# A change to a kernel

A Trainium2 kernel in raw Bass. Each change is traced through the code before it is run; then its result is given, and at the end why.

## The inputs

From the reference program:

~~~python
D_MODEL = 1024
BATCH = 1
SEQ = 256
DEPTH = 2
N_MEM = 256
HEAD_DIM = 64
ROT_DIM = HEAD_DIM // 4
ROPE_THETA = 500000.0
MEM_HEADS = 4
MEM_WIDTH = MEM_HEADS * HEAD_DIM
MIX_WIDTH = D_MODEL
PRIMARY_WIDTH = MIX_WIDTH - MEM_WIDTH
NSA_HEADS = PRIMARY_WIDTH // HEAD_DIM
NSA_KV_GROUPS = 3
NSA_GROUP_SIZE = NSA_HEADS // NSA_KV_GROUPS
NSA_KV_WIDTH = NSA_KV_GROUPS * HEAD_DIM
CMP_BLOCK = 32
CMP_STRIDE = 16
CMP_HIDDEN = 256
SEL_BLOCK = 64
SEL_TOPK = 16
WINDOW = 512
Q_BLOCK = 64
NSA_IN = PRIMARY_WIDTH + 6 * NSA_KV_WIDTH + 3 * NSA_HEADS + MEM_WIDTH
RWKV_HEADS = PRIMARY_WIDTH // HEAD_DIM
DECAY_LORA = 64
AAA_LORA = 64
GATE_LORA = 128
RWKV_SHIFT_W = 3 * PRIMARY_WIDTH + DECAY_LORA + AAA_LORA + GATE_LORA
RWKV_IN = RWKV_SHIFT_W + MEM_WIDTH
RWKV_GN_EPS = HEAD_DIM * 1e-5
FFN_HIDDEN = ((8 * D_MODEL + 3 * 256 - 1) // (3 * 256)) * 256
NORM_EPS = 1e-6
NEG = -1e30
FORCE = 1e6
kernel_name = 'hybrid_nsa_rwkv7_memory_trunk'
~~~

The reference program's inputs, by name, type and shape:

~~~text
x: float32 [1, 256, 1024]
mem: float32 [1, 256, 1024]
positions: int32 [1, 256]
mem_norm_g: float32 [1024]
w_mem_kv: float32 [1024, 512]
pre_mix_g: float32 [2, 1024]
post_mix_g: float32 [2, 1024]
pre_ffn_g: float32 [2, 1024]
post_ffn_g: float32 [2, 1024]
w_out: float32 [2, 1024, 1024]
w_ffn_in: float32 [2, 1024, 5632]
w_ffn_out: float32 [2, 2816, 1024]
nsa_w_in: float32 [1, 1024, 2212]
nsa_gate_b: float32 [1, 36]
nsa_cmp_pos_k: float32 [1, 32, 64]
nsa_cmp_pos_v: float32 [1, 32, 64]
nsa_cmp_k_w1: float32 [1, 2048, 256]
nsa_cmp_k_w2: float32 [1, 256, 64]
nsa_cmp_v_w1: float32 [1, 2048, 256]
nsa_cmp_v_w2: float32 [1, 256, 64]
rwkv_w_in: float32 [1, 1024, 2816]
rwkv_mu: float32 [1, 2560]
rwkv_w0: float32 [1, 768]
rwkv_w2: float32 [1, 64, 768]
rwkv_a0: float32 [1, 768]
rwkv_a2: float32 [1, 64, 768]
rwkv_g2: float32 [1, 128, 768]
rwkv_k_k: float32 [1, 768]
rwkv_k_a: float32 [1, 768]
rwkv_r_k: float32 [1, 12, 64]
rwkv_ln_g: float32 [1, 768]
rwkv_ln_b: float32 [1, 768]
~~~

## The kernel

This version passes the check below. Parts that the changes do not touch are left out, as marked.

~~~python
from contextlib import ExitStack
import numpy as np
import concourse.bass as bass
from concourse import mybir
ALU = mybir.AluOpType
ACT = mybir.ActivationFunctionType
AX = mybir.AxisListType
F32 = mybir.dt.float32
F32R = mybir.dt.float32r
I32 = mybir.dt.int32
P = 128
D = 1024
SEQ = 256
TT = SEQ // P
KD = D // P
# ... lines 16 to 40 left out
KF = FFN // P
# ... lines 42 to 60 left out
RAW, SPL = 6, 5
AHEAD = SPL - 3
SLOTS = 4
PIECE = 2048
def weight_pieces(w_mem_kv, nsa_w_in, w1k, w1v, w_out, w_ffn_in, w_ffn_out, rwkv_w_in):
# ... lines 66 to 69 left out
    for part in MEM_PARTS:
        out.append(kt_view(w_mem_kv)[:, part, :])
# ... lines 72 to 81 left out
    for layer in range(2):
        if layer == 1:
            start["rwkv"] = len(out)
# ... lines 85 to 90 left out
        for c in range(NFC):
            for part in range(2):
                out.append(kt_view(w_ffn_in[layer])[:, :, FFN * part + FC * c:FFN * part + FC * c + FC])
        start["down", layer] = len(out)
# ... lines 95 to 103 left out
def trunk(nc, x, mem, positions, mem_norm_g, w_mem_kv, pre_mix_g, post_mix_g, pre_ffn_g, post_ffn_g,
# ... lines 105 to 107 left out
    pieces, first = weight_pieces(w_mem_kv, nsa_w_in[0], nsa_cmp_k_w1[0], nsa_cmp_v_w1[0], w_out,
                                  w_ffn_in, w_ffn_out, rwkv_w_in[0])
    NPIECES = len(pieces)
    with ExitStack() as ctx:
# ... lines 112 to 123 left out
        w_lo = at(base[0], "w_lo", [P, RAW, PIECE], F32R)
        raw = put("w_raw", [P, RAW, PIECE])
        w_hi = put("w_hi", [P, SPL, PIECE], F32R)
        h = put("h", [P, TT, D])
        o_x = base[0]
        xx = put("x_hi_lo", [P, KD, 2, SEQ], F32R)
# ... lines 130 to 163 left out
        mh = at(o, "mem_hi", [P, KD, SEQ], F32R)
        ml = at(o + 8192, "mem_lo", [P, KD, SEQ], F32R)
# ... lines 166 to 263 left out
        landed = [sem(f"w_landed{i}") for i in range(RAW)]
        hi_done = sem("w_hi_done")
        lo_done = sem("w_lo_done")
# ... lines 267 to 322 left out
        def raw_view(i):
            src = pieces[i]
            return raw[:, i % RAW, 0:src.shape[1] * src.shape[2]].rearrange("p (k n) -> p k n", k=src.shape[1])
        def size(i):
            src = pieces[i]
            return src.shape[1] * src.shape[2]
        def kt_of(buf, i, k):
            src = pieces[i]
            n = src.shape[2]
            return buf[:, i % (RAW if buf is w_lo else SPL), k * n:(k + 1) * n]
        def tile_base(m, t):
            return 4 * (TT * m + t)
        land_value, count = [], [0] * RAW
        for i in range(NPIECES):
            count[i % RAW] += 16
            land_value.append(count[i % RAW])
        N_OUT, N_DOWN = KD // 2, KF // 2
# ... lines 340 to 342 left out
        DOWN_ORDER = by_tile_at_end(N_DOWN)
# ... lines 344 to 354 left out
        def up_bank(c, part):
            return 6 - 2 * part if c % 2 else 2 * part
# ... lines 357 to 366 left out
        def _(sp):
            def load_piece(i):
                if i >= RAW:
                    sp.wait_ge(used, i - RAW + 1)
                sp.dma_start(raw_view(i), pieces[i]).then_inc(landed[i % RAW], 16)
# ... lines 372 to 387 left out
        mem_units = [(f, t, "mem") for f in range(FT, KD) for t in range(TT)]
# ... lines 389 to 462 left out
        def _(pool):
# ... lines 464 to 473 left out
            link(pool.memset(posi[:], 0))
            pool.dma_start(posi[:, 0:TT], positions[0].rearrange("(t p) -> p t", p=P),
                           allow_slow_non_contiguous=True).then_inc(in_small, 16)
            for g in range(GROUPS):
                pool.dma_start(posi[g * NCMP:(g + 1) * NCMP, TT:TT + 1],
                               positions[:, CMP_BLOCK - 1:SEQ:CMP_STRIDE].rearrange("a n -> n a"),
                               allow_slow_non_contiguous=True).then_inc(in_small, 16)
            pool.dma_start(gateb[:], nsa_gate_b.to_broadcast([P, GATES])).then_inc(in_small, 16)
            for dst, src in ((w2k, nsa_cmp_k_w2), (w2v, nsa_cmp_v_w2)):
                pool.dma_start(dst[:], src[0].rearrange("(k p) n -> p k n", p=P)).then_inc(in_small, 16)
            for i in range(HALF):
                pool.memset(invf[:, :, i:i + 1], float(np.float32(ROPE_THETA) ** np.float32(-i / HALF))).then_inc(consts, 1)
            link(pool.memset(cmask[:], 0.0))
            pool.affine_select(cmask[:, P:], cmask[:, P:], [[-1, P]], ALU.is_ge, NEG, base=0,
                               channel_multiplier=1).then_inc(consts, 1)
            pool.wait_ge(consts, 4 + HALF)
            pool.tensor_copy(ident_r[:], ident[:])
            for b in range(2):
                pool.tensor_copy(cmask_r[:, b, :], cmask[:, P:])
            link(pool.memset(bcmask[:], 0.0))
            bc = bcmask[:].rearrange("p (t n) -> p t n", t=TT)
            pool.affine_select(bc, bc, [[P, TT], [-CMP_STRIDE, NCMP]], ALU.is_ge, NEG,
                               base=1 - CMP_BLOCK, channel_multiplier=1).then_inc(consts, 1)
            link(pool.memset(rowok[:], 1.0))
            pool.affine_select(rowok[:], rowok[:], [[P, TT]], ALU.is_ge, 0.0, base=1 - CMP_BLOCK,
                               channel_multiplier=1).then_inc(consts, 1)
            def load_gain(m):
                if m:
                    pool.wait_ge(p_tmp, 2 * TT * m)
                g = (post_mix_g, post_ffn_g)[m % 2]
                pool.dma_start(gain[:], g[m // 2:m // 2 + 1, :].to_broadcast([P, D])).then_inc(in_gain, 16)
            link(pool.memset(bones[:], 1.0))
            v = bones[:].rearrange("p (b c) -> p b c", c=HD)
            link(pool.affine_select(v, v, [[-HD, 2], [0, HD]], ALU.is_ge, 0.0, base=0, channel_multiplier=1))
            pool.affine_select(v, v, [[HD, 2], [0, HD]], ALU.is_ge, 0.0, base=HD - 1, channel_multiplier=-1).then_inc(consts, 1)
            pool.memset(cst[:, 2:3], 1.0).then_inc(consts, 1)
            load_gain(0)
            pool.wait_ge(in_small, 16 * 7)
            link(pool.tensor_copy(posf[:], posi[:]))
            shape = [P, 3, 2, HALF]
            for c in range(3):
                ins = pool.tensor_scalar(ang[:, c], invf[:], posf[:, c:c + 1], None, ALU.mult)
            link(ins)
            pool.tensor_scalar(turns[:, :, 0, :], ang[:, :, 0, :], 1.0 / (2 * np.pi), None, ALU.mult)
            link(pool.tensor_scalar(turns[:, :, 1, :], ang[:, :, 1, :], 1.0 / (2 * np.pi), 0.25, ALU.mult, ALU.add))
            link(pool.tensor_scalar(turns[:], turns[:], MAGIC, None, ALU.add))
            link(pool.tensor_scalar(turns[:], turns[:], -MAGIC, None, ALU.add))
            for part in TURN:
                link(pool.tensor_scalar(trig[:], turns[:], -float(part), None, ALU.mult))
                link(pool.tensor_tensor(ang[:], trig[:], ang[:], ALU.add))
            link(pool.tensor_scalar(ang[:, :, 1, :], ang[:, :, 1, :], float(np.pi / 2), None, ALU.add))
            PI = float(np.nextafter(np.float32(np.pi), np.float32(0)))
            pool.tensor_scalar(ang[:], ang[:], PI, -PI, ALU.min, ALU.max).then_inc(trig_r, 1)
            pool.wait_ge(tok_evA, 3)
            pool.wait_ge(tok_evD, 3)
            for t in range(TT):
# ... lines 530 to 535 stand in the diff
                for t in range(TT):
                    for c in range(2):
                        pool.tensor_copy(dup[:, t, 6 + 3 * b:9 + 3 * b, HD * c:HD * c + HD],
                                         pr[:, t, col:col + KVW].rearrange("p (j d) -> p j d", d=HD)).then_inc(dup_k, 1)
            keys_twice(0)
            pool.wait_ge(kp_f, 2)
            pool.memset(sc[:], 0.0).then_inc(cmp_set, 1)
            pool.wait_ge(cmp_set, 1)
            pool.wait_ge(c_kd, 1)
            for j in range(1, 3):
                link(pool.tensor_copy(vcs[CPAD * j:CPAD * j + NCMP], vcs[0:NCMP]))
            pool.tensor_copy(vcs[CPAD * 3:CPAD * 3 + NCMP], vcs[0:NCMP]).then_inc(cmp_set, 1)
            pool.wait_ge(cmp_set, 2)
            keys_twice(1)
            def scale_probs(layer):
                for i, unit in enumerate(UNITS[layer]):
                    u = UBASE[layer] + i
                    nbr, nk = branches(unit)
                    pool.wait_ge(a_coef, u + 1)
                    for e in range(2):
                        for b in range(nbr):
                            if (e, b) == (1, 1):
                                continue
                            v = SM[layer][u % SLOTS][:, e, b, 0:nk * P]
                            c = e * nbr + b
# ... lines 561 to 571 stand in the diff
                pool.memset(shb[i][:, :, 0:1], 0.0).then_inc(rwkv_ok, 1)
            pool.memset(cs[:, :, :, 0:1], 0.0).then_inc(rwkv_ok, 1)
            link(pool.memset(wide[:], 1.0))
            up = [[1, P]]
            m = [wide[:, i, :] for i in range(6)]
            for i in range(5):
                pool.affine_select(m[i], m[i], up, ALU.is_ge, 0.0, base=0 if i == 3 else -1, channel_multiplier=-1)
            link(pool.affine_select(m[5], m[5], [[-1, P]], ALU.is_ge, 0.0, base=-1, channel_multiplier=1))
            for i, n in ((0, SUB), (5, SUB), (4, BLK)):
                v = m[i].rearrange("p (b c) -> p b c", c=n)
                link(pool.affine_select(v, v, [[-n, P // n], [0, n]], ALU.is_ge, 0.0, base=0, channel_multiplier=1))
                link(pool.affine_select(v, v, [[n, P // n], [0, n]], ALU.is_ge, 0.0, base=n - 1, channel_multiplier=-1))
            link(pool.tensor_tensor(m[1], m[2], m[4], ALU.subtract))
            link(pool.tensor_tensor(m[4], m[4], m[0], ALU.subtract))
            for e in range(2):
                r = rows_of(e)
                pool.tensor_copy(tri[r, :, :], wide[r, :, CH * e:CH * e + CH]).then_inc(rwkv_ok, 1)
                pool.tensor_copy(id64[r, :], ident[r, CH * e:CH * e + CH]).then_inc(rwkv_ok, 1)
            scale_probs(1)
            for c in CHUNKS:
                pool.wait_ge(pv[c], step(DVE_STEPS, "Dt"))
                pool.tensor_tensor(tinv[:, c], x1[:, c, 0], spread(id64[:]), ALU.add).then_inc(pp[c], 1)
            for c in CHUNKS:
                pool.wait_ge(pa[c], step(ACT_STEPS, "A"))
                pool.tensor_tensor(off[:, c], x2[:, c, 0], spread(tri[:, 4, :]), ALU.mult).then_inc(pp[c], 1)
            for c in CHUNKS:
                pool.wait_ge(pp[c], step(POOL_STEPS, "H1"))
                pool.wait_ge(pm[c], step(PE_STEPS, "h2"))
# ... lines 600 to 605 stand in the diff
            link(pool.tensor_tensor(rT[:], rT[:], gT[:], ALU.mult))
# ... lines 607 to 612 stand in the diff
            def three(dst, ah, al, bh, bl, start, stop):
                pe.matmul(dst, ah, bh, start=start, stop=False)
                pe.matmul(dst, ah, bl, start=False, stop=False)
                return pe.matmul(dst, al, bh, start=False, stop=stop)
            def keep_busy(n):
                for _ in range(n):
                    pe.matmul(psum[:, 6, 0:P], ident[:], ident[:], start=True, stop=True)
            def gain_columns():
                pe.wait_ge(in_vecA, 16 * len(LOADS_A))
                pe.transpose(psum[:, 7, 0:NA], rowsA[:], ident[0:NA, 0:NA]).then_inc(vec_tp, 1)
            def input_turns(n):
                pe.wait_ge((in_mem, in_x)[n], 16)
                if n:
                    pe.wait_ge(n_lo, 4)
                src = (hn, h)[n]
                for b in range(KD // 2):
                    if n == 0 and b == KD // 4:
                        gain_columns()
                    for j in range(2):
                        k = 2 * b + j
                        for t in range(TT):
                            ins = pe.transpose(psum[:, b, j * SEQ + t * P:j * SEQ + (t + 1) * P],
                                               src[:, t, k * P:(k + 1) * P], ident[:])
                    ins.then_inc(n_tp, 1)
            def norm_tile(m, t):
                for half in range(2):
                    pe.wait_ge((q_scD, q_scA)[half], TT * m + t + 1)
                    for k in range(4 * half, 4 * half + 4):
                        ins = pe.transpose(quarter(m, t, k), hn[:, t, k * P:(k + 1) * P], ident[:])
                    ins.then_inc(j_tp, 1)
            def tok_strip(m, t, part, i):
                pe.wait_ge(lo_done, i + 1)
# ... lines 645 to 657 stand in the diff
                if kk % 2 == 0:
                    pe.wait_ge(n_lo, 4 * n + kk // 2 + 1)
            def memory_gemm():
                for part, ks in enumerate(MEM_PARTS):
                    if part == 2:
                        input_turns(1)
                    pe.wait_ge(lo_done, part + 1)
                    for t in range(TT):
                        for k in range(ks.start, ks.stop):
                            if t == 0:
                                normed(0, k)
                            ins = three(psum[:, GROUP_BANK[0] + t, :], mh[:, k, t * P:(t + 1) * P], ml[:, k, t * P:(t + 1) * P],
                                        kt_of(w_hi, part, k - ks.start), kt_of(w_lo, part, k - ks.start),
                                        start=k == 0, stop=k == KD - 1)
                        if part == 2 and t == 0:
                            ins.then_inc(tok_mm, 1)
                    ins.then_inc(used, 1)
            def token_gemm(p, ah, al, between={}):
                i0, dst = group(p)
                n = dst.shape[2]
                for hf in range(2):
                    pe.wait_ge(lo_done, i0 + hf + 1)
                    for t in range(TT):
                        if hf == 0 and p >= 2:
                            pe.wait_ge((tok_evA, tok_evD)[t], p if p == 5 else p - 1)
                        for k in range(4):
                            kk = 4 * hf + k
                            if p == 1 and t == 0:
                                normed(p, kk)
                            ins = three(psum[:, GROUP_BANK[p] + t, 0:n], ah[:, kk, t * P:(t + 1) * P],
                                        al[:, kk, t * P:(t + 1) * P], kt_of(w_hi, i0 + hf, k), kt_of(w_lo, i0 + hf, k),
                                        start=kk == 0, stop=kk == KD - 1)
                        if hf == 1 and t == 0:
                            ins.then_inc(tok_mm, 1)
                        if t == TT - 1:
                            ins.then_inc(used, 1)
                        if (hf, t) in between:
                            between[hf, t]()
            def turn(k):
                if 4 <= k < T_KW[0]:
                    pe.wait_ge((tp0A, tp0D)[k % 2], (k - 4) // 2 + 1)
                kind, n0, count = TURNS[k]
                for j in range(count):
                    n = n0 + j
                    for t in range(TT):
                        src = {"dup": lambda: dup[:, t, n, :], "q": lambda: pr[:, t, n * P:(n + 1) * P],
                               "mq": lambda: pr[:, t, O_MQ + n * P:O_MQ + (n + 1) * P],
                               "mk": lambda: mkv[:, t, n * P:(n + 1) * P]}[kind]()
                        ins = pe.transpose(psum[:, turn_at(k), j * SEQ + t * P:j * SEQ + (t + 1) * P], src, ident[:])
                ins.then_inc(tp0, 1)
            def cmp_gemm(kv):
                pe.wait_ge(kp_hi, kv + 1)
                pe.wait_ge(kp_lo, kv + 1)
                pe.wait_ge((tok_evA, tok_evD)[kv], 4)
                for hf in range(2):
                    i = first["cmp"] + 2 * kv + hf
                    pe.wait_ge(lo_done, i + 1)
                    for j in range(CJ // 2):
                        jj = CJ // 2 * hf + j
                        ins = three(psum[0:GROUPS * NCMP, 6 + kv, 0:CMP_HIDDEN], kph[kv][:, jj, :], kpl[kv][:, jj, :],
                                    kt_of(w_hi, i, j), kt_of(w_lo, i, j), start=jj == 0, stop=jj == CJ - 1)
# ... lines 719 to 855 left out
            def out_tile0(layer, j):
                if j == 0 and layer == 0:
                    pe.wait_ge(a_exp, N_UNITS - NMEM)
                full_gemm(first["out", layer], [(j, 0)], N_OUT, 2 * layer, xh, xl)
            def full_gemm(i0, order, n, m, ah, al, ready=None, base=0, n_ready=0):
                last = n - 1
                pairs = range(n) if m % 2 else OUT_PAIRS[m // 2]
                def half_piece(j, t, nh):
                    for k in range(2):
                        kk = 2 * pairs[j] + k
                        c = slice(512 * nh, 512 * nh + 512)
                        ins = three(psum[:, acc_bank(m, t) + nh, :], ah[:, kk, t * P:(t + 1) * P],
                                    al[:, kk, t * P:(t + 1) * P], kt_of(w_hi, i0 + j, k)[:, c],
                                    kt_of(w_lo, i0 + j, k)[:, c], start=j + k == 0,
# ... lines 870 to 872 left out
                for j, t in order:
                    if t and j in tail:
                        continue
                    if t == 0:
                        pe.wait_ge(lo_done, i0 + j + 1)
# ... lines 878 to 889 left out
                for j in tail:
                    if j == last and m < 3:
                        norm_tile(m, 0)
                    half_piece(j, 1, 1).then_inc(used, 1)
            def feature_strip(i, bank, between=None):
                pe.wait_ge(lo_done, i + 1)
                for j in range(2):
                    c = slice(P * j, P * j + P)
                    for k in range(KD):
                        ins = three(psum[:, bank, j * SEQ:(j + 1) * SEQ], kt_of(w_hi, i, k)[:, c], kt_of(w_lo, i, k)[:, c],
                                    xh[:, k, :], xl[:, k, :], start=k == 0, stop=k == KD - 1)
# ... lines 901 to 903 left out
            def wide_strip(i, bank):
                pe.wait_ge(lo_done, i + 1)
                cols = [slice(P * j, P * j + P) for j in range(2)]
                for k in range(KD):
                    for j in range(2):
                        pe.matmul(psum[:, bank + j, :], kt_of(w_hi, i, k)[:, cols[j]], xx[:, k, :, :].rearrange("p c n -> p (c n)"),
                                  start=k == 0, stop=False)
                    for j in range(2):
                        ins = pe.matmul(psum[:, bank + j, 0:SEQ], kt_of(w_lo, i, k)[:, cols[j]], xh[:, k, :],
                                        start=False, stop=k == KD - 1)
# ... lines 914 to 920 left out
            def ffn(layer):
                w0 = (NFC - 1) * layer
                tok_strips(2 * layer, first["up", layer])
                for c in range(1, NFC):
# ... lines 925 to 928 left out
                    for part in range(2):
                        if c == 1 and part == 1:
                            first_turns(layer)
                        wide_strip(first["up", layer] + 2 * c + part, up_bank(c, part))
                pe.wait_ge(up_mul, w0 + NFC - 2)
                full_gemm(first["down", layer], DOWN_ORDER, N_DOWN, 2 * layer + 1, hh, hl, up_lo, NFC * layer, NFC)
# ... lines 935 to 970 left out
            full_gemm(first["out", 0], [(j, 1) for j in range(N_OUT)], N_OUT, 0, xh, xl)
            ffn(0)
            def strip(q, between=None):
                if q >= 4:
                    pe.wait_ge(fm_out, q - 1)
                feature_strip(first["rwkv"] + q, 4 + q % 2, between)
# ... lines 977 to 997 left out
            tok_strips(1, first["rwkv"])
# ... lines 999 to 1177 left out
            def out_pieces(order):
                full_gemm(first["out", 1], order, N_OUT, 2, xh, xl)
# ... lines 1180 to 1196 left out
            def memory_rows(part, nh):
                kk = 2 * OUT_PAIRS[1][0] + part
                three(psum[:, acc_bank(2, 0) + nh, :], xh[:, kk, tile(0)], xl[:, kk, tile(0)],
                      kt_of(w_hi, first["out", 1], part)[:, HALVES[nh]], kt_of(w_lo, first["out", 1], part)[:, HALVES[nh]],
                      start=part == 0, stop=False)
            z_of_tokens(0)
            y_of_tokens(0).then_inc(k_z, 1)
            for c in range(NCH):
# ... lines 1205 to 1213 left out
                if c == NCH - 1:
                    pe.wait_ge(lo_done, first["out", 1] + 1)
# ... lines 1216 to 1242 left out
            out_pieces([(j, 1) for j in range(N_OUT)])
            ffn(1)
        @block.scalar
        def _(act):
            split = [0]
            def split_to(n):
                for i in range(split[0], min(n, NPIECES)):
                    act.wait_ge(landed[i % RAW], land_value[i])
                    if i >= SPL:
                        act.wait_ge(used, i - SPL + 1)
                    act.activation(w_hi[:, i % SPL, 0:size(i)], raw[:, i % RAW, 0:size(i)], ACT.Copy).then_inc(hi_done, 1)
                split[0] = max(split[0], min(n, NPIECES))
# ... lines 1255 to 1262 left out
            def norm_hi(n, pairs=range(KD // 2)):
# ... lines 1264 to 1339 left out
            def attention(layer):
                n = len(UNITS[layer])
                for s in range(n + LAG_V + 1):
# ... lines 1343 to 1353 left out
                    if layer == 0 and s in (n, n + 1):
                        split_to(first["out", 0] + N_OUT + s - n)
# ... lines 1356 to 1361 left out
            def post(m, t, last_piece):
# ... lines 1363 to 1367 left out
                else:
                    act.wait_ge(used, last_piece)
# ... lines 1370 to 1386 left out
            def tile_hi(m, t):
                n = TT * m + t
                for k in range(KD):
# ... lines 1390 to 1395 left out
            def tok_out(t):
                for q in range(2):
                    if t == 0:
                        act.wait_ge(f_mm, 2 + q + 1)
                    else:
                        act.wait_ge(used, first["rwkv"] + q + 1)
                    act.activation(tm[:, t, q, :], psum[:, turn_bank(1, t) + q, 0:FC], ACT.Copy).then_inc(f_ev, 1)
            def join(m, last_piece):
                for t in range(TT):
                    post(m, t, last_piece)
                    scale(m, t)
                    if t == 0:
                        split_to(last_piece + 2)
                        first_squares(m, 1)
                    tile_hi(m, t)
                if m == 1:
                    for t in range(TT):
                        tok_out(t)
                        split_to(last_piece + 4 + t)
                split_to(last_piece + 5)
            def ffn(layer):
# ... lines 1417 to 1432 left out
                for c in range(1, NFC):
                    i = i0 + 2 * c
                    split_to(i + 3 + AHEAD)
                    if c > 1:
                        act.wait_ge(up_mul, w0 + c - 1)
                    for part in range(2):
                        act.wait_ge(used, i + 1 + part)
                        bank = up_bank(c, part)
                        act.activation(side[:, part], psum[:, bank:bank + 2, SEQ:2 * SEQ], ACT.Copy).then_inc(up_side, 1)
                        if part == 0:
# ... lines 1443 to 1445 left out
                            split_to(i + 4 + AHEAD)
                hidden_hi(NFC - 1)
                load_sqrt()
                split_to(first["down", layer] + N_DOWN + 2)
# ... lines 1450 to 1473 left out
            for p in range(1, 5):
                i = group(p)[0]
                split_to(i + 3 + AHEAD)
# ... lines 1477 to 1484 left out
                split_to(i + 4 + AHEAD)
# ... lines 1486 to 1505 left out
            split_to(first["out", 0] + N_OUT + 1)
            join(0, first["out", 0] + N_OUT)
            ffn(0)
            join(1, first["down", 0] + N_DOWN)
            def strip_out(q):
                if q < 2:
                    act.wait_ge(f_tp, q + 1)
                else:
                    act.wait_ge(used, first["rwkv"] + q + 1)
# ... lines 1515 to 1531 left out
            for q in range(11):
                if q < 2:
                    split_to(first["rwkv"] + q + 3 + AHEAD)
                if q == MQ + 1:
                    exps(1, 0)
                if q == MQ + 2:
                    exps(1, 2)
                if q == MQ + 3:
                    probs_out(1, 0)
                strip_out(q)
                if q == MQ + 1:
                    exps(1, 1)
                if q == MQ + 2:
                    exps(1, 3)
                if q == 0:
                    act.wait_ge(shifted, 1)
                    act.activation(wg[0:LORA, 0, :], wg[0:LORA, 0, :], ACT.Tanh).then_inc(l_act, 1)
                if q == 1:
                    for j in range(FT // 2):
                        act.wait_ge(z_mm, j + 1)
                        for i in range(2):
                            f = 2 * j + i
                            ins = act.activation(lwT[:, f, :], psum[:, j, i * SEQ:(i + 1) * SEQ], ACT.Sigmoid, bias=col(B_W0, f))
                        ins.then_inc(z_ev, 1)
                    for j in range(FT // 2):
                        act.wait_ge(a_mm, j + 1)
                        for i in range(2):
                            f = 2 * j + i
                            ins = act.activation(aC[:, :, f, :], psum[:, (3, 6, 7)[j], i * SEQ:(i + 1) * SEQ].rearrange("p (c n) -> p c n", n=CH),
                                                 ACT.Sigmoid, bias=col(B_A0, f))
                        ins.then_inc(a_ev, 1)
                    act.activation(wg[:, 1, :], wg[:, 1, :], ACT.Sigmoid).then_inc(l_act, 1)
                if q == 3:
                    for j in range(FT // 2):
                        act.wait_ge(g_mm, j + 1)
                        act.activation(gT[:, 2 * j:2 * j + 2, :], psum[:, j, :].rearrange("p (j n) -> p j n", j=2), ACT.Copy).then_inc(g_ev, 1)
                    act.wait_ge(kk_ok, 1)
                    act.activation(eP_sq[:], kkT[:], ACT.Square).then_inc(sq_ok, 1)
                    act.wait_ge(a_ev, 3)
                    for f in range(FT):
                        ins = act.activation(vC[:, :, f, :], aC[:, :, f, :], ACT.Identity, bias=colM[:, 20 + f:21 + f], scale=col(B_KA, f))
                    ins.then_inc(l_act, 1)
                if 2 <= q < MQ - 1:
                    split_to(first["rwkv"] + q + 3 + AHEAD)
                if q == MQ:
                    split_to(first["rwkv"] + MQ + 2 + AHEAD)
                if q == 5:
                    act.wait_ge(ss_ev, 3)
                    act.activation(eP_sq[:], eP_sq[:], ACT.Ln).then_inc(s_act, 1)
                    act.wait_ge(s_act, 1)
                    act.activation(eP_sq[:], eP_sq[:], ACT.Exp, scale=-0.5).then_inc(ss_rt, 1)
                if q == 6:
                    act.wait_ge(cs_ok, 1)
                    act.activation(eP[:], cs[:], ACT.Exp, scale=-KAPPA).then_inc(ex_ok, 1)
                    act.activation(eN[:].rearrange("p f t n -> p (f t) n"),
                                   cs[:].rearrange("p f t n -> p (f t) n")[:, :, 1:], ACT.Exp, scale=KAPPA).then_inc(ex_ok, 1)
            probs_out(1, 2)
            act.wait_ge(used, first["rwkv"] + 11)
            act.wait_ge(a_pv, N_UNITS)
            act.activation(xh[:, FT:KD, :], psum[:, 7, :].rearrange("p (f n) -> p f n", n=SEQ), ACT.Copy).then_inc(a_hi, 1)
# ... lines 1592 to 1603 stand in the diff
            for c in CHUNKS:
                M(c, "j4")
                act.activation(tinv[:, c], six(2 * c + 1), ACT.Copy).then_inc(pa[c], 1)
            split_to(first["rwkv"] + 11 + 3 + AHEAD)
            for c in CHUNKS:
                M(c, "k16")
                act.activation(x1[:, c, 1], six(2 * c + 1), ACT.Copy).then_inc(pa[c], 1)
            for c in CHUNKS:
                M(c, "f16")
                act.activation(by_pair(x2[:, c, 1]), crossed((c, 0)), ACT.Copy).then_inc(pa[c], 1)
            def tok_copy(c, name, dst, i):
                M(c, name)
                act.activation(dst[:, c], six(2 * c + i), ACT.Copy).then_inc(pa[c], 1)
            def gn_square(c):
                act.wait_ge(gn_sub, c + 1)
                if c:
                    act.wait_ge(gn_var, c)
                act.activation(x2[:, 1, 1], yc[:, c % 2], ACT.Square).then_inc(gn_sq, 1)
            def gn_root(c):
                act.wait_ge(gn_var, c + 1)
                v = gst[1][:, c % 2, :]
                act.activation(v, v, ACT.Sqrt, bias=cst[:, 1:2], scale=1.0 / HD).then_inc(gn_rt, 1)
            def high(c):
                act.wait_ge(y_fin_ok, c + 1)
                act.activation(xh[:, 0:FT, tok(c)], x2[:, 2 + c % 2, 1], ACT.Copy).then_inc(y_hi, 1)
            for c in range(NCH):
                tok_copy(c, "v", vC, 1)
            act.activation(root_of_eps[:], cst[:, 0:1], ACT.Sqrt)
            for c in range(NCH - 1):
                tok_copy(c, "b", aC, 0)
                tok_copy(c, "k", kC, 1)
            for c in range(NCH):
                act.wait_ge(k_z, c + 1)
                act.activation(by_pair(zt[:]), crossed(z_at(c)), ACT.Copy).then_inc(k_zs, 1)
                if c == NCH - 1:
                    high(0)
                if c:
                    gn_square(c - 1)
                act.wait_ge(k_u, c + 1)
                act.activation(x2[:, 0, 1], six(U_BANK), ACT.Copy).then_inc(k_us, 1)
                if c:
                    gn_root(c - 1)
            high(1)
            gn_square(NCH - 1)
            gn_root(NCH - 1)
            high(2)
            high(3)
            split_to(first["out", 1] + N_OUT + 1)
            join(2, first["out", 1] + N_OUT)
            ffn(1)
            for t in range(TT):
                if t:
                    first_squares(3, t)
                post(3, t, first["down", 1] + N_DOWN)
        @block.vector
        def _(dve):
# ... lines 1660 to 1664 left out
            split = [0]
            def split_to(n):
                for i in range(split[0], min(n, NPIECES)):
                    dve.wait_ge(hi_done, i + 1)
                    dve.tensor_tensor(w_lo[:, i % RAW, 0:size(i)], raw[:, i % RAW, 0:size(i)], w_hi[:, i % SPL, 0:size(i)],
                                      ALU.subtract).then_inc(lo_done, 1)
                split[0] = max(split[0], min(n, NPIECES))
# ... lines 1672 to 1679 left out
            def norm_lo(n, pairs=range(KD // 2)):
                dl, dh = (ml, mh) if n == 0 else (xl, xh)
                for b in pairs:
                    dve.wait_ge(n_hi, 4 * n + b + 1)
                    for j in range(2):
                        k = 2 * b + j
                        c = NORM_COL[n] + k
                        ins = dve.scalar_tensor_tensor(dl[:, k, :], psum[:, b, j * SEQ:(j + 1) * SEQ], colA[:, c:c + 1],
                                                       dh[:, k, :], ALU.mult, ALU.subtract)
# ... lines 1689 to 1707 left out
            def rope(a, b, cos, sin, tmp, done=None):
# ... lines 1709 to 1712 left out
                dve.tensor_tensor(a, tmp[0], tmp[1], ALU.subtract)
# ... lines 1714 to 1767 left out
            def values_lo(layer, i):
# ... lines 1769 to 1772 left out
                dve.tensor_tensor(xl[:, f, tile(t)], psum[:, bank, cols], xh[:, f, tile(t)], ALU.subtract).then_inc(a_lo, 1)
# ... lines 1774 to 1783 left out
            def block_scores_out():
                dve.wait_ge(b_sc, 1)
                dve.wait_ge(cmp_set, 1)
                for t in range(TT):
# ... lines 1788 to 1794 left out
                    dve.tensor_tensor(v, v, cmx[:].unsqueeze(2).to_broadcast([P, HEADS, NCMP]), ALU.subtract).then_inc(b_sub, 1)
# ... lines 1796 to 1806 left out
            def attention(layer):
                n = len(UNITS[layer])
                for s in range(n + LAG_V + 2):
# ... lines 1810 to 1816 left out
                    if 0 <= s - 1 < n and (layer, s) != (0, 2):
                        factors(layer, s - 1)
                    if layer == 0 and s == 2:
                        turn_out(T_KW[1])
                    if 0 <= s - LAG_T < n:
                        probs_out(layer, s - LAG_T)
                    if layer == 0 and s == 3:
                        block_probs()
                    if 0 <= s - LAG_V - 1 < n:
                        values_lo(layer, s - LAG_V - 1)
                    if layer == 0 and n <= s <= n + 2:
                        split_to(first["out", 0] + N_OUT - 1 + s - n)
            def gained(m, t, i):
                dve.tensor_tensor(hn[:, t, HALVES[i]], psum[:, acc_bank(m, t) + i, :], gain[:, HALVES[i]], ALU.mult).then_inc(p_tmp, 1)
            def first_half(m, t):
                n = TT * m + t
                dve.wait_ge(p_sq, 2 * n + 1)
                gained(m, t, 0)
                dve.tensor_scalar(pbias[:, t:t + 1], psum2[:, t, 0:1], 1.0 / D, EPS, ALU.mult, ALU.add).then_inc(p_bias, 1)
            def post(m, t, last_piece):
                n = TT * m + t
                if t == 0:
                    dve.wait_ge(in_gain, 16 * (m + 1))
                    dve.wait_ge(p_acc, m + 1)
                    gained(m, t, 1)
                    first_half(m, t)
                else:
                    dve.wait_ge(p_sq, 2 * n + 2)
                    gained(m, t, 1)
                dve.wait_ge(p_rms, n + 1)
                dve.wait_ge(p_tmp, 2 * n + 2)
                link(dve.reciprocal(post_rin[:, t:t + 1], post_rms[:, t:t + 1]))
                for half in HALVES:
                    dve.scalar_tensor_tensor(h[:, t, half], hn[:, t, half], post_rin[:, t:t + 1], h[:, t, half],
                                             ALU.mult, ALU.add).then_inc(p_h, 1)
            def scale(m, t):
                n = TT * m + t
                dve.wait_ge(q_sq, 2 * n + 1)
                dve.tensor_scalar(hbias[:, t:t + 1], hsum[:, t, 0:1], 1.0 / D, EPS, ALU.mult, ALU.add).then_inc(q_bias, 1)
                dve.wait_ge(q_rms, n + 1)
                dve.reciprocal(rin[:, t:t + 1], rms[:, t:t + 1]).then_inc(q_inv, 1)
                dve.wait_ge(q_inv, n + 1)
                dve.wait_ge(p_h, 2 * n + 2)
                dve.tensor_scalar(hn[:, t, HALVES[0]], h[:, t, HALVES[0]], rin[:, t:t + 1], None, ALU.mult).then_inc(q_scD, 1)
            def tile_lo(m, t):
                n = TT * m + t
                for k in range(KD):
                    col = NORM_COL[m + 2] + k
                    if k % 2 == 0:
                        dve.wait_ge(j_hi, tile_base(m, t) + k // 2 + 1)
                    ins = dve.scalar_tensor_tensor(xl[:, k, tile(t)], quarter(m, t, k), colA[:, col:col + 1],
                                                   xh[:, k, tile(t)], ALU.mult, ALU.subtract)
                    if k % 2:
                        ins.then_inc(j_lo, 1)
            def join(m, last_piece):
                for t in range(TT):
# ... lines 1873 to 1881 stand in the diff
                i0 = first["up", layer]
                def hidden_lo(c):
                    dve.wait_ge(up_hi, NFC * layer + c + 1)
                    src = hid[:] if c else psum[:, 2, :].rearrange("p (j n) -> p j n", j=2)
                    dve.tensor_tensor(hl[:, 2 * c:2 * c + 2, :], src, hh[:, 2 * c:2 * c + 2, :],
                                      ALU.subtract).then_inc(up_lo, 1)
                for t in range(TT):
                    dve.wait_ge(c0_silu, TT * layer + t + 1)
                    if t == 0:
                        dve.wait_ge(f_mm, 2 * m + 2)
                    else:
                        dve.wait_ge(used, i0 + 2)
                    dve.tensor_tensor(hid[:, t, :], sg[:, t, :], psum[:, turn_bank(m, t) + 1, 0:FC], ALU.mult).then_inc(c0_mul, 1)
                for c in range(1, NFC):
                    i = i0 + 2 * c
                    split_to(i + 3 + AHEAD)
                    bank = up_bank(c, 0)
                    dve.wait_ge(up_side, 2 * (w0 + c - 1) + 1)
                    if c == 1:
                        dve.wait_ge(c0_mul, TT * (layer + 1))
                    dve.tensor_tensor(sg[:], psum[:, bank:bank + 2, 0:SEQ], side[:, 0], ALU.add).then_inc(up_gate, 1)
                    hidden_lo(c - 1)
                    dve.wait_ge(up_lo, NFC * layer + c)
                    split_to(i + 4 + AHEAD)
                    dve.wait_ge(up_side, 2 * (w0 + c - 1) + 2)
                    bank = up_bank(c, 1)
                    link(dve.tensor_tensor(hid[:], psum[:, bank:bank + 2, 0:SEQ], side[:, 1], ALU.add))
                    dve.wait_ge(up_silu, w0 + c)
                    dve.tensor_tensor(hid[:], sg[:], hid[:], ALU.mult).then_inc(up_mul, 1)
                hidden_lo(NFC - 1)
                split_to(first["down", layer] + N_DOWN + 2)
            split_to(1)
            dve.wait_ge(vec_ev, 1)
            norm_lo(0, range(2))
            split_to(2)
            norm_lo(0, range(2, 4))
            split_to(3)
            norm_lo(1)
            split_to(5)
            squares(0)
            inverses(0)
            token_out(0)
            squares(1)
            inverses(1)
            def block_inputs(kv):
                if kv == 0:
                    dve.wait_ge(tp0A, 2)
                    dve.wait_ge(tp0D, 2)
                else:
                    dve.wait_ge(kp_hi, 1)
                    dve.wait_ge(kp_lo, 1)
                dst = kpf[:].rearrange("p j (g n) -> p j g n", g=GROUPS)
                for half in range(2):
                    src = KC[:, 3 * kv:3 * kv + 3, CMP_STRIDE * half:CMP_STRIDE * (half + NCMP)].rearrange(
                        "p g (n j w) -> p j g n w", j=8, w=2)[:, :, :, :, 0]
                    col = (B_POSK, B_POSV)[kv] + 8 * half
# ... lines 1938 to 1942 left out
            def block_inputs_lo(kv):
                dve.wait_ge(kp_hi, kv + 1)
                dve.tensor_tensor(kpl[kv][:], kpf[:], kph[kv][:], ALU.subtract).then_inc(kp_lo, 1)
            small = [rt[:, 48 * k:48 * k + 48].rearrange("p (t h d) -> p t h d", t=TT, d=HALF) for k in range(4)]
            dve.wait_ge(trig_s, 1)
            for p in range(1, 5):
                i = group(p)[0]
                split_to(i + 3 + AHEAD)
# ... lines 1951 to 1959 left out
                split_to(i + 4 + AHEAD)
# ... lines 1961 to 1991 left out
            split_to(first["out", 0] + N_OUT + 1)
            join(0, first["out", 0] + N_OUT)
            ffn(0)
            join(1, first["down", 0] + N_DOWN)
# ... lines 1996 to 2023 left out
            for q in range(MQ):
# ... lines 2025 to 2032 left out
                if q < MQ - 1:
                    split_to(first["rwkv"] + q + 3 + AHEAD)
# ... lines 2035 to 2045 left out
                if q == 1:
# ... lines 2047 to 2054 left out
                    dve.tensor_tensor(v, v, mid[:].rearrange("p f t -> p (f t)").unsqueeze(2).to_broadcast([P, FT * TT, P + 1]),
                                      ALU.subtract).then_inc(cs_ok, 1)
# ... lines 2057 to 2067 left out
            split_to(first["rwkv"] + MQ + 2 + AHEAD)
# ... lines 2069 to 2086 left out
            dve.tensor_tensor(xl[:, FT:KD, :], psum[:, 7, :].rearrange("p (f n) -> p f n", n=SEQ), xh[:, FT:KD, :],
                              ALU.subtract).then_inc(a_lo, 1)
# ... lines 2089 to 2105 left out
            split_to(first["rwkv"] + 11 + 2)
            for name, after in (("V", "v"), ("W", "w")):
# ... lines 2108 to 2121 left out
                if name == "V":
                    split_to(first["rwkv"] + 11 + 3 + AHEAD - 1)
# ... lines 2124 to 2143 left out
            def gn_mean(c):
# ... lines 2145 to 2151 left out
                dve.tensor_tensor(by_pair(yc[:, c % 2]), y, by.unsqueeze(3).to_broadcast([P, 2, FH, CH]), ALU.subtract).then_inc(gn_sub, 1)
# ... lines 2153 to 2169 left out
            def finish_lo(c):
                yf = x2[:, 2 + c % 2, 1]
                dve.wait_ge(y_hi, c + 1)
                dve.tensor_tensor(xl[:, 0:FT, tok(c)], yf, xh[:, 0:FT, tok(c)], ALU.subtract).then_inc(y_lo, 1)
# ... lines 2174 to 2177 left out
            split_to(first["rwkv"] + 11 + 3 + AHEAD)
# ... lines 2179 to 2198 left out
            split_to(first["out", 1] + N_OUT + 1)
            join(2, first["out", 1] + N_OUT)
            ffn(1)
            for t in range(TT):
                if t:
                    first_half(3, t)
                post(3, t, first["down", 1] + N_DOWN)
# ... lines 2206 to 2222 left out
~~~

## The check

Each version is built for the chip and then run in the instruction-level simulator with its race detector on. The run must end, and the outputs must be finite and agree with the reference within bounds. A version can fail by a data race, a semaphore race, a deadlock, NaN or inf, wrong values, a read of memory that it has not written, or a refusal by the build. The simulator fills memory that was never written with NaN and refuses most reads of bytes that still belong to an earlier tile.

## Change 1, to the kernel above

~~~diff
--- before.py
+++ after.py
@@ -530,6 +530,11 @@
                 for c in range(2):
                     pool.tensor_copy(dup[:, t, 0:6, HD * c:HD * c + HD],
                                      pr[:, t, O_KC:O_KS].rearrange("p (j d) -> p j d", d=HD)).then_inc(dup_c, 1)
+            def low_part(i):
+                pool.wait_ge(hi_done, i + 1)
+                pool.wait_ge(lo_done, i)
+                pool.tensor_tensor(w_lo[:, i % RAW, 0:size(i)], raw[:, i % RAW, 0:size(i)], w_hi[:, i % SPL, 0:size(i)],
+                                   ALU.subtract).then_inc(lo_done, 1)
             def keys_twice(b):
                 pool.wait_ge(roped_k, b + 1)
                 col = (O_KS, O_KW)[b]
@@ -561,11 +566,13 @@
                             ins = pool.tensor_scalar(v, v, coef[:, u % SLOTS, c:c + 1], None, ALU.mult)
                     ins.then_inc(a_p, 1)
             scale_probs(0)
+            low_part(first["out", 0] + N_OUT + 1)
             load_gain(1)
             pool.wait_ge(j_tp, 2 * TT * 2)
             pool.dma_start(lora[0:LORA, :], rwkv_w2[0]).then_inc(in_lora, 16)
             pool.dma_start(lora[LORA:P, :], rwkv_a2[0]).then_inc(in_lora, 16)
             pool.dma_start(g2[:], rwkv_g2[0]).then_inc(in_lora, 16)
+            low_part(first["down", 0] + N_DOWN + 1)
             load_gain(2)
             pool.wait_ge(p_h, 2 * TT * 2)
             for i in range(2):
@@ -600,6 +607,7 @@
                 pool.tensor_tensor(x1[:, c, 0], x2[:, c, 0], spread(tri[:, 1, :]), ALU.mult).then_inc(pp[c], 1)
             pool.wait_ge(bo_ev, 3)
             pool.wait_ge(g_ev, 3)
+            pool.wait_ge(lo_done, first["rwkv"] + 11 + 3 + AHEAD - 1)
             for f in range(FT):
                 ins = pool.tensor_scalar(rT[:, f, :], rT[:, f, :], colB[:, B_LNB + f:B_LNB + f + 1], None, ALU.add)
             link(ins)
@@ -607,6 +615,7 @@
             for f in range(FT):
                 ins = pool.tensor_scalar(gT[:, f, :], gT[:, f, :], colB[:, B_LNG + f:B_LNG + f + 1], None, ALU.mult)
             ins.then_inc(gb_ok, 1)
+            low_part(first["out", 1] + N_OUT + 1)
             load_gain(3)
         @block.tensor
         def _(pe):
@@ -645,13 +654,13 @@
                 for k in range(KD):
                     if part == 0 and k % 2 == 0:
                         pe.wait_ge(j_lo, tile_base(m, t) + k // 2 + 1)
+                    if t == 0 and part == 1 and k == KD - 2:
+                        norm_tile(m, 1)
                     ins = three(psum[:, turn_bank(m, t) + part, 0:FC], xh[:, k, tile(t)], xl[:, k, tile(t)],
                                 kt_of(w_hi, i, k), kt_of(w_lo, i, k), start=k == 0, stop=k == KD - 1)
                 ins.then_inc(used if t else f_mm, 1)
             def tok_strips(m, i):
                 for t in range(TT):
-                    if t:
-                        norm_tile(m, t)
                     for part in range(2):
                         tok_strip(m, t, part, i + part)
             def normed(n, kk):
@@ -1592,12 +1601,13 @@
             act.wait_ge(sf_ok, 1)
             act.activation(sfac[:], sfac[:], ACT.Exp, scale=-KAPPA).then_inc(s_act, 1)
             act.wait_ge(s_act, 2)
-            split_to(first["rwkv"] + 11 + 3)
+            split_to(first["rwkv"] + 11 + 1)
             def M(c, n):
                 act.wait_ge(pm[c], step(PE_STEPS, n))
             for c in CHUNKS:
                 act.wait_ge(pv[c], step(DVE_STEPS, "D"))
                 act.activation(x2[:, c, 0], six(2 * c), ACT.Copy).then_inc(pa[c], 1)
+            split_to(first["rwkv"] + 11 + 3)
             for c in CHUNKS:
                 M(c, "f4")
                 act.activation(by_pair(x2[:, c, 1]), crossed((c, 0)), ACT.Copy).then_inc(pa[c], 1)
@@ -1873,9 +1883,10 @@
                     post(m, t, last_piece)
                     scale(m, t)
                     if t == 0:
-                        split_to(last_piece + 2)
                         first_half(m, 1)
                     tile_lo(m, t)
+                dve.wait_ge(lo_done, last_piece + 2)
+                split[0] += 1
                 split_to(last_piece + 5)
             def ffn(layer):
                 m, w0 = 2 * layer, (NFC - 1) * layer
~~~

### Trace

1. The hunks, in order.
 - Pool gains `low_part(i)`: waits on `hi_done` and `lo_done`, reads raw slot i%6 and `w_hi` slot i%5, writes `w_lo` slot i%6, increments `lo_done`.
 - Pool calls it for pieces `first["out", 0]+N_OUT+1` and `first["down", 0]+N_DOWN+1`.
 - Pool gains a wait on `lo_done` before the rT adds.
 - Pool calls it for `first["out", 1]+N_OUT+1`.
 - On PE, `norm_tile(m, 1)` moves from before the second token tile into `tok_strip(m, 0, 1)`, ahead of k = 6.
 - ACT splits pieces up to rwkv+12 first, and up to rwkv+14 only after the "D" copies.
 - DVE `join` loses `split_to(last_piece + 2)` and gains `wait_ge(lo_done, last_piece + 2)` with `split[0] += 1`.

2. Constants. FFN = ((8192+767)//768)*256 = 11*256 = 2816, so KF = 22, N_DOWN = 11 and N_OUT = 4. RAW = 6, SPL = 5, AHEAD = 2. Two engines now increment `lo_done`, so its count names a piece only if each piece is reduced once, in index order.

3. Legality of `low_part`. It is an fp32/float32r subtract with all operands in SBUF. The Trainium skill's PSUM page bars GpSimd from PSUM, and no PSUM operand appears here. DVE runs the same operation on the same tiles. The shapes match through `size(i)`.

4. Join m = 0. Let L = `first["out", 0]+4`. Does DVE arrive with `split[0]` = L+1? Attention ends with `split_to(first["out", 0] + N_OUT - 1 + s - n)` at s = n+2, which gives L+1. The later `split_to(first["out", 0] + N_OUT + 1)` is then a no-op. DVE has done indices 0..L and `lo_done` reaches L+1. Pool piece L+1 waits `hi_done` >= L+2 and `lo_done` >= L+1, and raises the count to L+2. DVE waits for L+2, sets split to L+2, and goes on with L+2..L+4. Each piece is done once.

5. Can m = 0 deadlock through the moved `norm_tile(0, 1)`? PE part 1 waits `lo_done` for the second up piece. Pool reaches its call after `scale_probs(0)`, whose inputs come from attention. ACT's `join` still has `split_to(last_piece + 2)` at t == 0, giving `hi_done` L+2. PE then reaches k = 6 and waits for q_scD/q_scA of tile 1, which DVE and ACT produce without needing that piece. No cycle is seen in the printed lines.

6. Join m = 1. Let L = `first["down", 0]+11`. What is `split[0]` on entry? DVE `ffn(0)` ends with `split_to(first["down", layer] + N_DOWN + 2)`, that is `split_to(L+2)`, and the diff leaves that line alone. DVE therefore handles indices up to L+1 itself, and `lo_done` reaches L+2. In the old code the removed `split_to(last_piece + 2)` did nothing for m = 1, whereas for m = 0 it did one piece. The new code treats both joins alike.

7. So Pool's `low_part(first["down", 0] + N_DOWN + 1)` is index L+1, a piece DVE already reduces. Does some wait put Pool's repeat write safely before PE's use? Ahead of it on Pool stands `pool.wait_ge(j_tp, 2 * TT * 2)`, that is 8. Each `norm_tile` gives 2 increments: m = 0 gives 4, and m = 1 gives 2 for tile 0 and 2 for tile 1. The eighth comes from `norm_tile(1, 1)`.

8. That call now sits in `tok_strip(1, 0, 1, i + 1)` ahead of k = 6. In `tok_strips(1, first["rwkv"])` the strip pieces are `first["rwkv"]` and the next one. `start["rwkv"] = len(out)` is set as layer 1 begins, after the layer 0 down pieces, so `first["rwkv"]` = L as far as the printed lines show, and part 1 is piece L+1. PE passes `wait_ge(lo_done, L+2)` on DVE's own increments. Pool is thus not needed for PE to advance, and no deadlock arises here.

9. After the eighth `j_tp`, PE issues `three(...)` for k = 6 and 7 of piece L+1, reading `kt_of(w_lo, i, k)` from slot (L+1)%6, and later reads the whole slot again for t = 1. Pool is released by the same `j_tp`, issues three `lora`/`g2` DMAs, finds `hi_done` >= L+2 and `lo_done` >= L+1 already true, and writes all of that slot. Is there any wait on `used` in `low_part`? None is printed. PE has no wait on this second write, since `lo_done` was already L+2. Pool's write and PE's reads of one `w_lo` slot are unordered.

10. Might matching bytes excuse it? The accesses stay unordered, which a race detector reports whatever the values. Moreover SP may reload raw slot (L+1)%6 for piece L+7, and ACT may overwrite `w_hi` slot (L+1)%5 for piece L+6, once `used` counts piece L+1. Neither waits for Pool's extra read.

11. Counting on. DVE's wait for L+2 passes on its own increments. `split[0] += 1` makes it L+3, and `split_to(L+5)` does indices L+3 and L+4. Index L+2 is reduced by nobody. Pool's surplus increment fills the count, so PE's `wait_ge(lo_done, L+3)` for rwkv strip 2 can be met by Pool or by DVE's piece L+3, a semaphore race, and the strip uses a slot that nobody reduced. These come after the access clash in step 9, though Pool's increment is also unordered with DVE's wait.

12. Join m = 2. `split_to(first["out", 1] + N_OUT + 1)` leaves DVE at last_piece+1, and Pool's index is last_piece+1, so the pattern of step 4 holds.

13. The Pool wait before the rT adds asks for `lo_done` >= rwkv+15, which DVE's printed `split_to(first["rwkv"] + 11 + 3 + AHEAD - 1)` after "V" supplies. Whether "V" depends on those rT adds lies in left-out lines.

14. ACT's late split to rwkv+14 follows the "D" copies. DVE's `split_to(first["rwkv"] + 11 + 2)` needs it, and the DVE lines producing "D" are left out. The banks in `quarter` and `turn_bank` are also left out, so the transposes inside the open group are not judged.

15. Weighing. Joins 0 and 2 account for each piece once. At join 1 DVE's unchanged `ffn` line already covers piece L+1, so Pool repeats it. The first fault met is Pool's rewrite of a `w_lo` slot while PE's matmuls read it, on every schedule, since the same `j_tp` increment frees both. The ambiguous `lo_done` count and the missing piece L+2 follow. The forecast is a data race, with a semaphore race the nearest alternative.

Verdict before the run: it fails with a data race (chance of passing: 4 in 100).

### Result

The version failed with a data race.

~~~text
RaceCondition: Single-core race (core 0)
WRITE(w_lo_49) without proper synchronization with prior op READ(w_lo_49) which is PE instruction #1948, but this WRITE is only synchronized with PE instructions through #1946.
Prior Instruction I-2895 :  PE Matmult out=[dt.float32@ps_set+512:[[4096, 128], [1, 256]]] in=[dt.float32r@w_lo_49_set+3584:[[12288, 128], [1, 256]], dt.float32r@x_hi_lo_53_set+3072:[[4096, 128], [1, 128]]] start_tensor_calc=False stop_tensor_calc=False tile_size=(128, 128) tile_position=(0, 0) 
Current Instruction I-570 :  PL TensorTensor wait:S[w_lo_done]>=55 out=[dt.float32r@w_lo_49_set+2048:[[12288, 128], [1, 2048]]] in=[dt.float32@w_raw_50_set+2048:[[12288, 128], [1, 2048]], dt.float32r@w_hi_51_set:[[10240, 128], [1, 2048]]] op=AluOpType.subtract  update:S[w_lo_done]++1
~~~

## Trying a fix

Step 9 found this: #570 is Pool's `low_part` for piece 55, in `w_lo` slot 1 (+2048); #1948 is PE's k = 6 read (+3584). To keep the hand-over to Pool at join 1, the repair must make DVE's `ffn(0)` stop before piece 55 and put Pool's turn before its `j_tp` wait, else both stall.

~~~diff
--- before.py
+++ after.py
@@ -569,9 +569,9 @@
             low_part(first["out", 0] + N_OUT + 1)
             load_gain(1)
+            low_part(first["down", 0] + N_DOWN + 1)
             pool.wait_ge(j_tp, 2 * TT * 2)
             pool.dma_start(lora[0:LORA, :], rwkv_w2[0]).then_inc(in_lora, 16)
             pool.dma_start(lora[LORA:P, :], rwkv_a2[0]).then_inc(in_lora, 16)
             pool.dma_start(g2[:], rwkv_g2[0]).then_inc(in_lora, 16)
-            low_part(first["down", 0] + N_DOWN + 1)
             load_gain(2)
             pool.wait_ge(p_h, 2 * TT * 2)
@@ -1921,5 +1921,5 @@
                     dve.tensor_tensor(hid[:], sg[:], hid[:], ALU.mult).then_inc(up_mul, 1)
                 hidden_lo(NFC - 1)
-                split_to(first["down", layer] + N_DOWN + 2)
+                split_to(first["down", layer] + N_DOWN + 1)
             split_to(1)
             dve.wait_ge(vec_ev, 1)
~~~

DVE leaves `ffn(0)` at `lo_done` 55, Pool raises it to 56 once `hi_done` reaches 56, and PE waits for 56 before reading the piece. DVE waits for 56, advances `split[0]` to 56 and continues with piece 56, so none is repeated or skipped. In layer 1 the bound is likely capped by `NPIECES`. The remaining risks are the transposes inside an open group, whose banks are not printed, and the late Pool wait before the rT adds. Chance of passing: 84 in 100.

The patched version passed the check.

The pass confirms that with Pool as sole owner of piece 55 each piece is reduced once and Pool's turn ahead of the `j_tp` wait does not stall. It is a cure: join 1 keeps the hand-over to Pool, and no part of the change is given up. That the layer 1 bound is capped by `NPIECES` was a guess at left-out lines, harmless in this run. The patched version was not run on a chip.

## Why change 1 failed

The rule, from the message: a compute write must be synchronized with every earlier read of its bytes by another engine. Before the change, DVE alone wrote `w_lo`, once per piece and in index order. It waited on `hi_done`, which ACT raised after `act.wait_ge(used, i - SPL + 1)`, and PE read only after `lo_done`.

A chip would be harmed too. By the code, DVE skips piece 56, so a strip multiplies with a slot that nobody reduced.

The trace in hindsight. The cause found is the real one. Steps 6 to 9 decided it: DVE's unchanged `ffn` line, the eighth `j_tp` placed before k = 6, and no wait on `used` in `low_part`. The words of step 15, that the same `j_tp` increment frees both, are loose: PE makes that increment and does not wait on it, so of the two it releases Pool alone.

The second fault, of step 11, follows from the printed code but was not reported. The patched version lacks it: DVE enters join 1 at L+1, and after `split[0] += 1` it enters `split_to(L+5)` at L+2, so piece L+2 is reduced. Nor is Pool's increment surplus any longer: DVE no longer reduces piece 55, so only Pool's increment can meet DVE's wait for 56.

Steps 13 and 14 left points open that rested on left-out lines. The patched version keeps the Pool wait before the rT adds, the late ACT split and the moved `norm_tile`, so the simulator accepts them together. Joins 0 and 2, steps 4, 5 and 12, are accepted likewise.

To carry over. When one engine takes over a piece from another's counted stream, check at every call site, with real indices, that the old owner's earlier calls do not already cover that piece, and that the new owner's turn comes before any wait that itself depends on the piece; a helper shared by several joins can enter each with a different count.
